# Two-layer token mixer: windowed pooling layer, then top-k indexed causal attention

A Trainium2 kernel in Tile, and a series of changes to it. Each change is traced through the code, then its result is given.

The kernel runs 512 tokens through a pooling layer and an attention layer, each with a conditioned norm, and finishes with a last norm. Weights arrive in `unit` tiles by DMA in the order of `plan`, and each is split into a rounded high half and a remainder, so every product with them is three TensorE matmuls accumulating in PSUM. `bank()` deals accumulators over four `acc` and three `att` slots in a cycle of seven, `bank4()` uses `acc` alone, and `misc()` has one slot of its own. Side work waits in the queues `hot` and `bg`, which `step` pops between weight units so that VectorE and ScalarE work is issued among the matmuls. Semaphores are generated from the recorded accesses, and a tile's slot passes on once all accessors of its former tenant have finished.

## The kernel

This version passes the check below.

~~~python
from collections import deque
from contextlib import ExitStack
import concourse.bass as bass
import concourse.tile as tile
from concourse import mybir
from concourse._compat import with_exitstack
from concourse.masks import make_identity
F32 = mybir.dt.float32
F32R = mybir.dt.float32r
I32 = mybir.dt.int32
AF = mybir.ActivationFunctionType
OP = mybir.AluOpType
PSUM = bass.MemoryType.PSUM
DRAM = bass.MemoryType.DRAM
D = 2048
T = 512
KT = D // 128
EPS = 1e-6
HEADS = 16
IHEADS = 16
TOP_K = 128
ATTN_SCALE = 128 ** -0.5
IDX_SCALE = (16 ** -0.5) * (64 ** -0.5)
NEG = -1e30
GONE = -3e38
IW = 368
LOOK = 2
NH0 = 2
NH1 = 1
TWO_PI = 6.283185307179586
MAGIC = 12582912.0
C1 = 6.28125
C2 = 0.00193500518798828125
C3 = TWO_PI - C1 - C2
FREQ32 = [1.0, 0.44036659598350525, 0.1939227432012558, 0.08539710193872452,
          0.03760603070259094, 0.016560440883040428, 0.007292664609849453,
          0.0032114461064338684, 0.0014142135623842478, 0.0006227724370546639,
          0.00027424818836152554, 0.00012076973507646471, 5.3182957344688475e-05,
          2.34199997066753e-05, 1.0313385246263351e-05, 4.541670477919979e-06]
FREQ16 = [1.0, 0.1939227432012558, 0.03760603070259094, 0.007292664609849453,
          0.0014142135623842478, 0.00027424818836152554, 5.3182957344688475e-05,
          1.0313385246263351e-05]
@with_exitstack
def trunk(ctx, tc, xT, cols, crow, pos, modT, win, wgrp, wout0, widx, wgate, wqkv, wout1, out):
    nc = tc.nc
    mm = nc.tensor.matmul
    cp = ctx.enter_context(tc.tile_pool(name="cp", bufs=1))
    hp = ctx.enter_context(tc.tile_pool(name="hp", bufs=1))
    wp = ctx.enter_context(tc.tile_pool(name="wp", bufs=2))
    tp = ctx.enter_context(tc.tile_pool(name="tp", bufs=1))
    dp = ctx.enter_context(tc.tile_pool(name="dp", bufs=1, space=DRAM))
    ps = ctx.enter_context(tc.tile_pool(name="ps", bufs=1, space=PSUM))
    turn = [0]
    def bank4():
        return ps.tile([128, 512], F32, name="acc", tag="acc", bufs=4)
    def att():
        return ps.tile([128, 512], F32, name="att", tag="att", bufs=3)
    def misc():
        return ps.tile([128, 512], F32, name="misc", tag="misc", bufs=1)
    def bank():
        turn[0] += 1
        return bank4() if turn[0] % 7 < 4 else att()
    def tmp(shape=(128, 528)):
        return tp.tile(list(shape), F32, name="tmp", tag="tmp", bufs=4)
    cl = cp.tile([128, 160], F32, name="cl")
    ng, mb_ = cl[:, 0:32], cl[:, 32:128]
    pscale, fg = cl[:, 128:144], cl[:, 144:160]
    ones = cp.tile([128, 128], F32, name="ones")
    nc.gpsimd.memset(ones, 1.0)
    ident = cp.tile([128, 128], F32, name="ident")
    make_identity(nc, ident)
    b1 = cp.tile([128, 2, KT], F32, name="b1")
    Ac = cp.tile([128, 2, KT], F32, name="Ac")
    Bc = cp.tile([128, 2, KT], F32, name="Bc")
    Gc = cp.tile([128, 2, KT], F32, name="Gc")
    acc = cp.tile([128, T], F32, name="acc")
    rbc = cp.tile([128, T], F32, name="rbc")
    corr = cp.tile([128, 4, 16], F32, name="corr")
    for g in range(4):
        w = 2 << g
        for t in range(w - 1):
            nc.gpsimd.memset(corr[:, g, t:t + 1], w / (t + 1.0))
    bg = deque()
    done = set()
    hot = deque()
    debt = [0.0]
    def step(n=1, nhot=1):
        for _ in range(nhot):
            if hot:
                hot.popleft()()
        debt[0] += n() if callable(n) else n
        while debt[0] >= 1.0:
            debt[0] -= 1.0
            if bg:
                bg.popleft()()
    def drain():
        while hot:
            hot.popleft()()
        while bg:
            bg.popleft()()
    def ensure(label):
        while label not in done:
            bg.popleft()()
    def unit(src, w):
        st = wp.tile([128, 2, w], F32, name="st", tag="st", bufs=3)
        nc.sync.dma_start(st, src)
        wh = wp.tile([128, 2, w], F32R, name="wh", tag="wh", bufs=3)
        nc.scalar.copy(wh, st)
        wl = wp.tile([128, 2, w], F32R, name="wl", tag="wl", bufs=3)
        nc.vector.tensor_tensor(wl, st, wh.bitcast(F32), op=OP.subtract)
        return wh, wl
    groups = [(0, 1), (1, 3), (3, 6), (6, 8)]
    chunks = [0, 1, 4, 2, 5, 3, 6, 7]
    plan = [(win[c, kp], 512) for k0, k1 in groups for c in chunks for kp in range(k0, k1)]
    plan += [(wgrp[g, kp], 512) for g in range(4) for kp in range(2)]
    plan += [(wout0[c, kp], 512) for c in (0, 1, 2, 3, 2, 3) for kp in range(8)]
    plan += [(widx[c, kp], IW) for c in (0, 1, 0, 1, 2) for kp in range(8)]
    plan += [(wgate[c, kp], 512) for c in range(4) for kp in range(8)]
    plan += [(wqkv[h, kp], 384) for h in range(HEADS) for kp in range(8)]
    plan += [(wout1[c, kp], 512) for c in (0, 1, 2, 3, 3) for kp in range(8)]
    ready = deque()
    def prefetch(n):
        while plan and len(ready) < n:
            ready.append(unit(*plan.pop(0)))
    def next_unit():
        prefetch(LOOK + 1)
        return ready.popleft()
    def split(hi, lo, src):
        nc.scalar.copy(hi, src)
        nc.vector.tensor_tensor(lo, src, hi.bitcast(F32), op=OP.subtract)
    def gemm_t(kps, rhs, new_bank, evac, t0=0, t1=T, nstep=1, nhot=1, mid={}):
        banks = []
        for n, kp in enumerate(kps):
            wh, wl = next_unit()
            for m in range(4):
                if n == 0:
                    banks.append(new_bank())
                o = banks[m][:, 0:t1 - t0]
                for kk in range(2):
                    rh, rl = rhs(2 * kp + kk)
                    ms = slice(m * 128, m * 128 + 128)
                    first = n == 0 and kk == 0
                    last = n == len(kps) - 1 and kk == 1
                    mm(o, wh[:, kk, ms], rh[:, t0:t1], start=first, stop=False)
                    mm(o, wh[:, kk, ms], rl[:, t0:t1], start=False, stop=False)
                    mm(o, wl[:, kk, ms], rh[:, t0:t1], start=False, stop=last)
                if n == len(kps) - 1:
                    evac(m, o)
            if n in mid:
                mid[n]()
            step(nstep, nhot)
    def gemm_n(w, tts, new_bank, evac, nstep=0, nhot=0, mid={}):
        banks = {}
        for kp in range(8):
            wh, wl = next_unit()
            for tt in tts:
                if kp == 0:
                    banks[tt] = new_bank()
                o = banks[tt][:, 0:w]
                ts = slice(tt * 128, tt * 128 + 128)
                for kk in range(2):
                    hi, lo = hT[2 * kp + kk]
                    mm(o, hi[:, ts], wh[:, kk, :], start=kp == 0 and kk == 0, stop=False)
                    mm(o, hi[:, ts], wl[:, kk, :], start=False, stop=False)
                    mm(o, lo[:, ts], wh[:, kk, :], start=False, stop=kp == 7 and kk == 1)
                if kp == 7:
                    evac(tt, o)
            if kp in mid:
                mid[kp]()
            step(nstep, nhot)
    def mod_sum(mp, i, row, dst):
        st = mp.tile([128, D], F32, name="ms", tag="ms", bufs=3)
        nc.sync.dma_start(st, modT[i, row])
        nc.vector.scalar_tensor_tensor(st, st, 1.0, cell["cb"], op0=OP.mult, op1=OP.mult, accum_out=dst)
    def mod_shift(mp, i, j):
        def run():
            s = cp.tile([128, 1], F32, name="msum", tag="msum", bufs=4)
            mod_sum(mp, i, j, s)
            nc.vector.tensor_tensor(Bc[:, i, j:j + 1], s, mb_[:, 48 * i + j:48 * i + j + 1], op=OP.add)
        return run
    def mod_scale(mp, i, j, after=None):
        def run():
            s = cp.tile([128, 1], F32, name="msum", tag="msum", bufs=4)
            mod_sum(mp, i, 16 + j, s)
            nc.vector.scalar_tensor_tensor(Ac[:, i, j:j + 1], s, b1[:, i, j:j + 1],
                                           ng[:, 16 * i + j:16 * i + j + 1], op0=OP.add, op1=OP.mult)
            if after:
                after()
        return run
    def mod_gate(mp, i, j):
        def run():
            s = cp.tile([128, 1], F32, name="msum", tag="msum", bufs=4)
            mod_sum(mp, i, 32 + j, s)
            c0 = 48 * i + 32 + j
            nc.vector.tensor_tensor(Gc[:, i, j:j + 1], s, mb_[:, c0:c0 + 1], op=OP.add)
            done.add(("g", i, j))
        return run
    cell = {}
    def cond_rows(pool, rows):
        cr = rows()
        nc.sync.dma_start(cr, crow)
        cb = pool.tile([128, D], F32, name="cb")
        for q in range(4):
            p = bank()
            mm(p, ones[0:1, :], cr[:, 512 * q:512 * q + 512], start=True, stop=True)
            nc.scalar.activation(cb[:, 512 * q:512 * q + 512], p, AF.Silu)
        cell["cb"] = cb
    def norm_r(t0, t1):
        nb = (t1 - t0) // 128
        p = misc()
        for j in range(nb):
            mm(p[:, j:j + 1], acc[:, t0 + j * 128:t0 + j * 128 + 128], ones[:, 0:1], start=True, stop=True)
        s = tp.tile([128, 4, 4], F32, name="nrm", tag="nrm", bufs=2)
        v, r, u, iv = (s[:, a, 0:nb] for a in range(4))
        nc.vector.tensor_scalar(v, p[:, 0:nb], 1.0 / D, EPS, op0=OP.mult, op1=OP.add)
        nc.vector.reciprocal(iv, v)
        nc.scalar.activation(r, iv, AF.Sqrt)
        nc.gpsimd.tensor_tensor(u, r, r, op=OP.mult)
        nc.gpsimd.tensor_tensor(u, u, v, op=OP.mult)
        nc.gpsimd.tensor_scalar(u, u, -0.5, 1.5, op0=OP.mult, op1=OP.add)
        nc.gpsimd.tensor_tensor(r, r, u, op=OP.mult)
        return r
    def norm_b(r, t0, t1):
        p2 = misc()
        for j in range((t1 - t0) // 128):
            nc.tensor.transpose(p2[:, j * 128:j * 128 + 128], r[:, j:j + 1].to_broadcast([128, 128]), ident)
        nc.scalar.copy(rbc[:, t0:t1], p2[:, 0:t1 - t0])
    def add_square(x_ap, t0, t1, first, new=None, to=None):
        a = acc if to is None else to
        if first:
            nc.scalar.activation(a[:, t0:t1], x_ap, AF.Square)
        else:
            sq = new() if new else tmp()
            nc.scalar.activation(sq[:, 0:t1 - t0], x_ap, AF.Square)
            nc.vector.tensor_tensor(a[:, t0:t1], a[:, t0:t1], sq[:, 0:t1 - t0], op=OP.add)
    hT = {}
    def hslots(k):
        return (hp.tile([128, T], F32R, name=f"hi{k}", tag=f"hi{k}"),
                hp.tile([128, T], F32R, name=f"lo{k}", tag=f"lo{k}"))
    def make_h(i, k, x_ap, t0, t1):
        n = t1 - t0
        t = tmp()
        nc.vector.scalar_tensor_tensor(t[:, 0:n], x_ap, Ac[:, i, k:k + 1], rbc[:, t0:t1],
                                       op0=OP.mult, op1=OP.mult)
        if t0 == 0:
            hT[k] = hslots(k)
        hi, lo = hT[k]
        nc.scalar.activation(hi[:, t0:t1], t[:, 0:n], AF.Identity, bias=Bc[:, i, k:k + 1])
        nc.vector.scalar_tensor_tensor(lo[:, t0:t1], t[:, 0:n], Bc[:, i, k:k + 1],
                                       hi[:, t0:t1].bitcast(F32), op0=OP.add, op1=OP.subtract)
    x1d = dp.tile([KT, 128, T], F32, name="x1d")
    x1s = {}
    es = ExitStack()
    pp = es.enter_context(tc.tile_pool(name="pp", bufs=1))
    em = ExitStack()
    ml = em.enter_context(tc.tile_pool(name="ml", bufs=1))
    cond_rows(ml, lambda: ml.tile([1, D], F32, name="cr", tag="ms", bufs=3))
    nc.sync.dma_start(cl, cols)
    for i in range(2):
        nc.vector.tensor_scalar(b1[:, i, :], mb_[:, 48 * i + 16:48 * i + 32], 1.0, None, op0=OP.add)
    mod_scale(ml, 0, 0)()
    acc2 = hp.tile([128, T], F32, name="acc2", tag="lo0")
    xs = []
    for k in range(KT):
        x_t = hp.tile([128, T], F32, name=f"x{k}", tag=f"hi{k}")
        nc.sync.dma_start(x_t, xT[k])
        add_square(x_t, 0, T, k < 2, lambda: hp.tile([128, T], F32, name=f"sq{k}", tag=f"lo{k}"),
                   to=(acc, acc2)[k % 2])
        xs.append(x_t)
    nc.vector.tensor_tensor(acc, acc, acc2, op=OP.add)
    mod_shift(ml, 0, 0)()
    prefetch(1)
    norm_b(norm_r(0, T), 0, T)
    def mk(k):
        return lambda: (make_h(0, k, xs[k], 0, T), done.add(("h", k)))
    mk(0)()
    for k in range(1, KT):
        bg.append(mod_shift(ml, 0, k))
        bg.append(mod_scale(ml, 0, k, after=mk(k)))
    for k in range(KT):
        bg.append(mod_gate(ml, 0, k))
    for k in range(KT):
        bg.append(mod_shift(ml, 1, k))
        bg.append(mod_scale(ml, 1, k))
    def trig(freq, name):
        h = len(freq)
        fr = ml.tile([128, h], F32, name=name + "f")
        for j, f in enumerate(freq):
            nc.gpsimd.memset(fr[:, j:j + 1], f)
        cs = cp.tile([128, 4, 2 * h], F32, name=name + "c")
        sn = cp.tile([128, 4, 2 * h], F32, name=name + "s")
        ang = ml.tile([128, 3, 4, h], F32, name=name + "a")
        a, n, b = ang[:, 0], ang[:, 1], ang[:, 2]
        for tt in range(4):
            nc.vector.tensor_scalar(a[:, tt, :], fr, posf[:, tt:tt + 1], None, op0=OP.mult)
        nc.vector.tensor_scalar(n, a, 1.0 / TWO_PI, MAGIC, op0=OP.mult, op1=OP.add)
        nc.vector.tensor_scalar(n, n, -MAGIC, None, op0=OP.add)
        for cst in (C1, C2, C3):
            nc.vector.scalar_tensor_tensor(a, n, -cst, a, op0=OP.mult, op1=OP.add)
        nc.vector.tensor_scalar(a, a, 3.1415925, -3.1415925, op0=OP.min, op1=OP.max)
        nc.scalar.activation(sn[:, :, h:2 * h], a, AF.Sin)
        nc.vector.tensor_scalar(sn[:, :, 0:h], sn[:, :, h:2 * h], -1.0, None, op0=OP.mult)
        nc.vector.tensor_scalar(n, a, -1.0, None, op0=OP.mult)
        nc.vector.tensor_tensor(b, a, n, op=OP.max)
        nc.vector.tensor_scalar(b, b, -1.0, TWO_PI / 4, op0=OP.mult, op1=OP.add)
        nc.scalar.activation(cs[:, :, 0:h], b, AF.Sin)
        nc.vector.tensor_copy(cs[:, :, h:2 * h], cs[:, :, 0:h])
        return cs, sn
    rot = {}
    posf = cp.tile([128, 4], F32, name="posf")
    def load_pos():
        posi = hp.tile([128, 4], I32, name="posi", tag="lo4")
        nc.sync.dma_start(posi, pos)
        nc.vector.tensor_copy(posf, posi)
    pv, pg = {}, {}
    pace = lambda: 1.0 if ("h", KT - 1) not in done else 0.35
    def pool_item(mt):
        g = mt // 4
        w = 2 << g
        def run():
            v = pv[mt]
            a, src = v, v
            s = 1
            n = 0
            while s < w:
                b = tmp((128, 528))
                lo = 2 * s - 1
                nc.vector.tensor_tensor(b[:, lo:528], a[:, lo:528], a[:, lo - s:528 - s], op=OP.add)
                a = b
                s *= 2
                n += 1
            nc.vector.tensor_tensor(a[:, 16:15 + w], a[:, 16:15 + w], corr[:, g, 0:w - 1], op=OP.mult)
            nc.vector.scalar_tensor_tensor(v[:, 16:528], a[:, 16:528], 1.0 / w, v[:, 16:528],
                                           op0=OP.mult, op1=OP.subtract)
            done.add(("pool", mt))
        return run
    for gi, (k0, k1) in enumerate(groups):
        if gi == 2:
            hot.append(load_pos)
            bg.append(lambda: rot.update(a=trig(FREQ32, "ra")))
            bg.append(lambda: rot.update(i=trig(FREQ16, "ri")))
        for c in chunks:
            def evac(m, o, c=c, gi=gi):
                mt = 4 * c + m
                if c < 4:
                    if gi == 0:
                        pv[mt] = pp.tile([128, 528], F32, name=f"pv{mt}", tag=f"pv{mt}")
                        nc.gpsimd.memset(pv[mt][:, 0:16], 0.0)
                        nc.scalar.copy(pv[mt][:, 16:528], o)
                    else:
                        nc.vector.tensor_tensor(pv[mt][:, 16:528], pv[mt][:, 16:528], o, op=OP.add)
                    if gi == len(groups) - 1:
                        hot.append(pool_item(mt))
                else:
                    mt -= 16
                    if gi == 0:
                        pg[mt] = pp.tile([128, T], F32, name=f"pg{mt}", tag=f"pg{mt}")
                        nc.scalar.copy(pg[mt], o)
                    else:
                        nc.vector.tensor_tensor(pg[mt], pg[mt], o, op=OP.add)
                    if gi == len(groups) - 1:
                        nc.scalar.activation(pg[mt], pg[mt], AF.Silu)
            for k in range(2 * k0, 2 * k1):
                if k:
                    ensure(("h", k))
            gemm_t(range(k0, k1), lambda k: hT[k], bank, evac, nstep=pace)
    yT = {}
    while hot:
        hot.popleft()()
    for g in range(4):
        pooled = {}
        for kk in range(4):
            k = 4 * g + kk
            hi, lo = hslots(k)
            split(hi, lo, pv[k][:, 16:528])
            pooled[kk] = (hi, lo)
        def evac(m, o, g=g):
            mt = 4 * g + m
            y = tmp((128, T))
            nc.vector.scalar_tensor_tensor(y, o, pscale[:, mt:mt + 1], pg[mt], op0=OP.mult, op1=OP.mult)
            yh = pp.tile([128, T], F32R, name=f"yh{mt}", tag=f"pv{mt}")
            yl = pp.tile([128, T], F32R, name=f"yl{mt}", tag=f"pg{mt}")
            split(yh, yl, y)
            yT[mt] = (yh, yl)
        gemm_t(range(2), lambda k: pooled[k], bank, evac, nstep=1)
    def out_evac(i, c, t0, t1, keep):
        def evac(m, o):
            mt = 4 * c + m
            if ("g", i, mt) not in done:
                ensure(("g", i, mt))
            xr = tp.tile([128, T], F32, name="xr", tag="xr", bufs=2)
            n = t1 - t0
            nc.sync.dma_start(xr[:, 0:n], (xT if i == 0 else x1d)[mt][:, t0:t1])
            dst = keep(mt, t0, t1)
            nc.vector.scalar_tensor_tensor(dst, o, Gc[:, i, mt:mt + 1], xr[:, 0:n], op0=OP.mult, op1=OP.add)
            if i == 0:
                nc.sync.dma_start(x1d[mt][:, t0:t1], dst)
            add_square(dst, t0, t1, mt == 0)
            if i == 1:
                nc.scalar.activation(dst, dst, AF.Copy, scale=fg[:, mt:mt + 1])
        return evac
    def keep0(mt, t0, t1):
        if mt < 12:
            return tmp((128, T))[:, 0:t1 - t0]
        if t0 == 0:
            x1s[mt] = xp.tile([128, T], F32, name=f"x1s{mt}", tag=f"x1s{mt}")
        return x1s[mt][:, t0:t1]
    for c in range(2):
        gemm_t(range(8), lambda k: yT[k], bank, out_evac(0, c, 0, T, keep0), nstep=2.0)
    drain()
    em.close()
    xp = es.enter_context(tc.tile_pool(name="xp", bufs=1))
    def h1_item(k, t0, t1):
        def run():
            if k < 12:
                xr = xp.tile([128, 256], F32, name="xh", tag="xh", bufs=8)
                nc.sync.dma_start(xr, x1d[k][:, t0:t1])
                make_h(1, k, xr, t0, t1)
            else:
                make_h(1, k, x1s[k][:, t0:t1], t0, t1)
        return run
    def h1_hooks(t0, t1):
        cell = {}
        def first():
            cell["r"] = norm_r(t0, t1)
        def second():
            norm_b(cell["r"], t0, t1)
            hot.extend(h1_item(k, t0, t1) for k in range(KT))
        return first, second
    a0, b0 = h1_hooks(0, 256)
    a1, b1_ = h1_hooks(256, T)
    for t0, hooks in ((0, {}), (256, {0: a0, 2: b0})):
        for c in (2, 3):
            gemm_t(range(8), lambda k: yT[k], bank, out_evac(0, c, t0, t0 + 256, keep0), t0, t0 + 256,
                   nstep=0, nhot=NH0, mid=hooks if c == 2 else {})
    early = []
    for c in range(2):
        gemm_n(IW, (0, 1), bank, lambda tt, o, c=c: early.append((tt, c, o)), nhot=NH1,
               mid={1: a1, 4: b1_} if c == 0 else {})
    while hot:
        hot.popleft()()
    es.close()
    (cosa, sina), (cosi, sini) = rot["a"], rot["i"]
    def rope(pool, tag, x, cs, sn, shape, h):
        bc = lambda t: t[:, :, None, :].to_broadcast(shape[:3] + [t.shape[-1]])
        nel = shape[1] * shape[2]
        t1 = pool.tile([128, nel, 2 * h], F32, name="rt1", tag=tag + "1").rearrange("p (a b) c -> p a b c", a=shape[1])
        t2 = pool.tile([128, nel, 2 * h], F32, name="rt2", tag=tag + "2").rearrange("p (a b) c -> p a b c", a=shape[1])
        nc.vector.tensor_tensor(t1, x, bc(cs), op=OP.mult)
        nc.vector.tensor_tensor(t2[:, :, :, 0:h], x[:, :, :, h:2 * h], bc(sn[:, :, 0:h]), op=OP.mult)
        nc.vector.tensor_tensor(t2[:, :, :, h:2 * h], x[:, :, :, 0:h], bc(sn[:, :, h:2 * h]), op=OP.mult)
        nc.vector.tensor_tensor(x, t1, t2, op=OP.add)
    ac = ctx.enter_context(tc.tile_pool(name="ac", bufs=1))
    dmask = ac.tile([128, 128], F32, name="dmask")
    nc.gpsimd.memset(dmask, 0.0)
    nc.gpsimd.affine_select(out=dmask, in_=dmask, compare_op=OP.is_ge, fill=NEG, base=0,
                            pattern=[[-1, 128]], channel_multiplier=1)
    mbias = [dmask] + [ac.tile([128, (q + 1) * 128], F32, name=f"mbias{q}") for q in range(1, 4)]
    ey = ExitStack()
    yp = ey.enter_context(tc.tile_pool(name="yp", bufs=1))
    es = ExitStack()
    ip = es.enter_context(tc.tile_pool(name="ip", bufs=1))
    inat = ip.tile([128, 4, 3 * IW], F32, name="inat")
    for tt, c, o in early:
        nc.scalar.copy(inat[:, tt, c * IW:(c + 1) * IW], o)
    for c, tts in ((0, (2, 3)), (1, (2, 3)), (2, (0, 1, 2, 3))):
        gemm_n(IW, tts, bank,
               lambda tt, o, c=c: nc.scalar.copy(inat[:, tt, c * IW:(c + 1) * IW], o))
    ki = inat[:, :, 0:64]
    rope(ip, "rk", inat[:, :, 0:64].rearrange("p t (o d) -> p t o d", o=1)[:, :, :, 0:16], cosi, sini, [128, 4, 1, 16], 8)
    rope(ip, "rq", inat[:, 1:4, 80:1104].rearrange("p t (o d) -> p t o d", o=16)[:, :, :, 0:16],
         cosi[:, 1:4, :], sini[:, 1:4, :], [128, 3, 16, 16], 8)
    ki2 = ip.tile([128, 4, 128], F32, name="ki2")
    for s in range(2):
        nc.vector.tensor_copy(ki2[:, :, 64 * s:64 * s + 64], ki)
    wi = ip.tile([128, 4, 16], F32, name="wi")
    nc.vector.tensor_scalar(wi, inat[:, :, 64:80], IDX_SCALE, None, op0=OP.mult)
    kih = ip.tile([128, T], F32R, name="kih")
    kil = ip.tile([128, T], F32R, name="kil")
    def k_prep():
        p = att()
        for tt in range(4):
            nc.tensor.transpose(p[:, tt * 128:tt * 128 + 128], ki2[:, tt, :], ident)
        split(kih, kil, p)
    score = [None] + [ip.tile([128, (q + 1) * 128], F32, name=f"score{q}") for q in range(1, 4)]
    qs_ = {}
    def q_prep(h):
        p = misc()
        for tt in range(1, 4):
            nc.tensor.transpose(p[:, (tt - 1) * 128:tt * 128], iq2[h][:, tt - 1, :], ident)
        q = ip.tile([128, 384], F32R, name="qi", tag="qi", bufs=2)
        nc.scalar.copy(q, p[:, 0:384])
        nc.vector.tensor_tensor(q[64:128, :], p[64:128, 0:384], q[64:128, :].bitcast(F32), op=OP.subtract)
        qs_[h] = q
    iq2 = {}
    def q_dup(h):
        d = ip.tile([128, 3, 128], F32, name="iq2", tag="iq2", bufs=2)
        src = inat[:, 1:4, 80 + 64 * h:144 + 64 * h]
        nc.gpsimd.tensor_copy(d[:, :, 0:64], src)
        nc.gpsimd.tensor_copy(d[:, :, 64:128], src)
        iq2[h] = d
    def score_item(h):
        def run():
            if h + 2 < IHEADS:
                q_dup(h + 2)
            if h + 1 < IHEADS:
                q_prep(h + 1)
            q = qs_[h]
            for qb in range(1, 4):
                n = (qb + 1) * 128
                o = att()[:, 0:n]
                qs = slice((qb - 1) * 128, qb * 128)
                mm(o, q[:, qs], kih[:, 0:n], start=True, stop=False)
                mm(o, q[:, qs], kil[:, 0:n], start=False, stop=True)
                r = tmp()[:, 0:n]
                nc.scalar.activation(r, o, AF.Relu)
                sc = wi[:, qb, h:h + 1]
                if h == 0:
                    nc.vector.tensor_scalar(score[qb], r, sc, None, op0=OP.mult)
                else:
                    nc.vector.scalar_tensor_tensor(score[qb], r, sc, score[qb], op0=OP.mult, op1=OP.add)
        return run
    q_dup(0)
    q_dup(1)
    hot.append(lambda: (k_prep(), q_prep(0)))
    hot.extend(score_item(h) for h in range(IHEADS))
    def topk_items(qb):
        n = (qb + 1) * 128
        m8 = ip.tile([128, 8], F32, name=f"m8_{qb}")
        s = score[qb]
        def begin():
            nc.gpsimd.affine_select(out=s[:, qb * 128:n], in_=s[:, qb * 128:n], compare_op=OP.is_ge, fill=NEG,
                                    base=0, pattern=[[-1, 128]], channel_multiplier=1)
        def rnd():
            nc.vector.max(m8, s)
            nc.vector.match_replace(s, m8, s, GONE)
        def end():
            nc.vector.tensor_scalar(mbias[qb], s, -2e38, NEG, op0=OP.is_gt, op1=OP.mult)
            done.add(("mask", qb))
        return [begin] + [rnd] * (TOP_K // 8) + [end]
    for qb in range(1, 4):
        bg.extend(topk_items(qb))
    y = {}
    def gate_evac(c):
        def evac(m, o):
            mt = 4 * c + m
            y[mt] = yp.tile([128, T], F32, name=f"y{mt}")
            nc.scalar.activation(y[mt], o, AF.Silu)
        return evac
    for c in range(4):
        gemm_t(range(8), lambda k: hT[k], bank4, gate_evac(c), nstep=3.4 if c > 1 else 0)
    drain()
    es.close()
    es = ExitStack()
    ap = es.enter_context(tc.tile_pool(name="ap", bufs=1))
    def head_items(h, nat):
        x = nat.rearrange("p t (o d) -> p t o d", o=3)
        cell = {}
        items = []
        def prep():
            rope(ap, "rh", x[:, :, 0:2, 0:32], cosa, sina, [128, 4, 2, 32], 16)
            for s, nm in ((0, "q"), (1, "k")):
                p = att()
                for tt in range(4):
                    nc.tensor.transpose(p[:, tt * 128:tt * 128 + 128], x[:, tt, s, :], ident)
                a = ap.tile([128, T], F32R, name=nm + "h", tag=nm + "h", bufs=2)
                b = ap.tile([128, T], F32R, name=nm + "l", tag=nm + "l", bufs=2)
                split(a, b, p)
                cell[nm] = (a, b)
            vh = ap.tile([128, 4, 128], F32R, name="vh", tag="vh", bufs=2)
            vl = ap.tile([128, 4, 128], F32R, name="vl", tag="vl", bufs=2)
            split(vh, vl, x[:, :, 2, :])
            cell["v"] = (vh, vl)
            cell["ph"] = ap.tile([128, 4, T], F32R, name="ph", tag="ph")
            cell["pl"] = ap.tile([128, 4, T], F32R, name="pl", tag="pl")
        items.append(prep)
        def soft(qb):
            def run():
                n = (qb + 1) * 128
                (qh, ql), (kh, kl) = cell["q"], cell["k"]
                o = att()[:, 0:n]
                qs = slice(qb * 128, qb * 128 + 128)
                mm(o, qh[:, qs], kh[:, 0:n], start=True, stop=False)
                mm(o, qh[:, qs], kl[:, 0:n], start=False, stop=False)
                mm(o, ql[:, qs], kh[:, 0:n], start=False, stop=True)
                lg = ap.tile([128, n], F32, name="lg", tag="lg", bufs=3)
                st = ap.tile([128, 4], F32, name="stt", tag="stt", bufs=6)
                nc.vector.tensor_tensor_reduce(out=lg, in0=o, in1=mbias[qb], scale=1.0, scalar=GONE,
                                               op0=OP.add, op1=OP.max, accum_out=st[:, 0:1])
                nc.vector.tensor_scalar(st[:, 1:2], st[:, 0:1], -ATTN_SCALE, None, op0=OP.mult)
                nc.scalar.activation(lg, lg, AF.Exp, scale=ATTN_SCALE, bias=st[:, 1:2], accum_out=st[:, 2:3])
                nc.vector.reciprocal(st[:, 3:4], st[:, 2:3])
                nc.vector.tensor_scalar(lg, lg, st[:, 3:4], None, op0=OP.mult)
                cell["p", qb] = lg
            return run
        def trans(qb):
            def run():
                n = (qb + 1) * 128
                lg = cell["p", qb]
                p = att()
                for sb in range(qb + 1):
                    nc.tensor.transpose(p[:, sb * 128:sb * 128 + 128], lg[:, sb * 128:sb * 128 + 128], ident)
                qs = slice(qb * 128, qb * 128 + 128)
                split(cell["ph"][:, 0:qb + 1, qs], cell["pl"][:, 0:qb + 1, qs],
                      p[:, 0:n].rearrange("p (a b) -> p a b", b=128))
            return run
        def pvs():
            o = misc()
            vh, vl = cell["v"]
            ph, pl = cell["ph"], cell["pl"]
            for sb in range(4):
                r = slice(sb * 128, T)
                mm(o[:, r], vh[:, sb, :], ph[:, sb, r], start=sb == 0, stop=False)
                mm(o[:, r], vh[:, sb, :], pl[:, sb, r], start=False, stop=False)
                mm(o[:, r], vl[:, sb, :], ph[:, sb, r], start=False, stop=sb == 3)
            nc.vector.tensor_tensor(y[h], o, y[h], op=OP.mult)
        items += [soft(0), soft(1), lambda: (soft(2)(), trans(0)()), lambda: (soft(3)(), trans(1)()),
                  trans(2), trans(3), pvs]
        return items
    for h in range(HEADS):
        nat = ap.tile([128, 4, 384], F32, name="nat", tag="nat", bufs=1)
        gemm_n(384, (0, 1, 2, 3), bank4,
               lambda tt, o, nat=nat: nc.scalar.copy(nat[:, tt, :], o), nstep=1)
        drain()
        bg.extend(head_items(h, nat))
    yT = {}
    def y_split(k):
        yT[k] = hslots(k)
        split(yT[k][0], yT[k][1], y[k])
    for k in range(KT - 1):
        y_split(k)
    bg.append(lambda: y_split(KT - 1))
    early = []
    gemm_t(range(8), lambda k: yT[k], bank4, lambda m, o: early.append((m, o)), nstep=2)
    drain()
    es.close()
    ey.close()
    es = ExitStack()
    op_ = es.enter_context(tc.tile_pool(name="op", bufs=1))
    x2 = [op_.tile([128, T], F32, name=f"x2_{k}") for k in range(KT)]
    def keep1(mt, t0, t1):
        return x2[mt][:, t0:t1]
    bg.append(lambda: cond_rows(op_, lambda: op_.tile([1, D], F32, name="cr", tag="ms", bufs=3)))
    for k in range(4):
        bg.append(mod_gate(op_, 1, k))
    for m, o in early:
        nc.scalar.copy(x2[m], o)
        bg.append(lambda m=m: out_evac(1, 0, 0, T, keep1)(m, x2[m]))
    for k in range(4, KT):
        bg.append(mod_gate(op_, 1, k))
    for c in range(1, 3):
        gemm_t(range(8), lambda k: yT[k], bank, out_evac(1, c, 0, T, keep1), nstep=1)
    fin = {}
    def fin_r(t0):
        fin[t0] = norm_r(t0, t0 + 256)
    def fin_item(t0, tt, hf):
        def run():
            r = fin[t0]
            f = op_.tile([128, 1024], F32, name="fin", tag="fin", bufs=3)
            c0 = t0 + tt * 128
            for q in range(2):
                p = bank()
                for kk in range(4):
                    k = 8 * hf + 4 * q + kk
                    nc.tensor.transpose(p[:, kk * 128:kk * 128 + 128], x2[k][:, c0:c0 + 128], ident)
                dst = f[:, q * 512:q * 512 + 512]
                if q == 0:
                    nc.scalar.activation(dst, p, AF.Copy, scale=r[:, tt:tt + 1])
                else:
                    nc.vector.tensor_scalar(dst, p, r[:, tt:tt + 1], None, op0=OP.mult)
            nc.sync.dma_start(out[c0:c0 + 128, hf * 1024:hf * 1024 + 1024], f)
        return run
    def fin_items(t0):
        return [fin_item(t0, tt, hf) for tt in range(2) for hf in range(2)]
    gemm_t(range(8), lambda k: yT[k], bank, out_evac(1, 3, 0, 256, keep1), 0, 256, nstep=0)
    gemm_t(range(8), lambda k: yT[k], bank, out_evac(1, 3, 256, T, keep1), 256, T, nstep=0,
           mid={0: lambda: fin_r(0), 2: lambda: hot.extend(fin_items(0))})
    fin_r(256)
    hot.extend(fin_items(256))
    drain()
    es.close()
def kernel(x, c, positions, norm_g, mod_w, mod_b, pool_w_in, pool_w_grp, pool_scale, pool_w_out,
           attn_w_in, attn_w_out, final_g):
    import numpy as np
    import concourse.bacc as bacc
    from concourse.bass_utils import run_bass_kernel_spmd
    A = lambda a: np.asarray(a)
    x, c, positions, norm_g, mod_w, mod_b = map(A, (x, c, positions, norm_g, mod_w, mod_b))
    pool_w_in, pool_w_grp, pool_scale, pool_w_out = map(A, (pool_w_in, pool_w_grp, pool_scale, pool_w_out))
    attn_w_in, attn_w_out, final_g = map(A, (attn_w_in, attn_w_out, final_g))
    def col(v):
        return v.reshape(-1, 128).T
    def units(w, cw):
        k, n = w.shape
        return w.reshape(k // 256, 2, 128, n // cw, cw).transpose(3, 0, 2, 1, 4)
    wa = attn_w_in[0]
    qkv = wa[:, :6144].reshape(8, 2, 128, 3, 16, 128).transpose(4, 0, 2, 1, 3, 5)
    widx = np.concatenate([wa[:, 9216:9296], wa[:, 8192:9216]], axis=1)
    ins = {
        "xT": x[0].T.reshape(16, 128, 512),
        "cols": np.concatenate([col(norm_g), col(mod_b), col(pool_scale[0]), col(final_g)], axis=1),
        "crow": c,
        "pos": positions[0].reshape(4, 128).T,
        "modT": mod_w.transpose(0, 2, 1).reshape(2, 48, 128, 2048),
        "win": units(pool_w_in[0], 512),
        "wgrp": np.stack([units(pool_w_grp[0, g], 512)[0] for g in range(4)]),
        "wout0": units(pool_w_out[0], 512),
        "widx": units(widx, IW),
        "wgate": units(wa[:, 6144:8192], 512),
        "wqkv": qkv.reshape(16, 8, 128, 2, 384),
        "wout1": units(attn_w_out[0], 512),
    }
    ins = {k: np.ascontiguousarray(v) for k, v in ins.items()}
    nc = bacc.Bacc("TRN2", target_bir_lowering=False, num_devices=1,
                   dynamic_dma_scratch_size=1024)
    aps = {k: nc.dram_tensor(k, v.shape, mybir.dt.from_np(v.dtype), kind="ExternalInput").ap()
           for k, v in ins.items()}
    o = nc.dram_tensor("out", (T, D), F32, kind="ExternalOutput").ap()
    with tile.TileContext(nc) as tc:
        trunk(tc, **aps, out=o)
    r = run_bass_kernel_spmd(nc, [ins], core_ids=[0]).results[0]["out"]
    return r.reshape(1, T, D)
~~~

## The check

Each version is built for the chip and then run in the instruction-level simulator with its race detector on. The run must end, and the outputs must be finite and agree with the reference within bounds. A version can fail by a data race (a PSUM bank conflict among them), a semaphore race, a deadlock, NaN or inf, wrong values, a read of memory that it has not written, or a refusal by the build. The simulator fills memory that was never written with NaN and refuses most reads of bytes that still belong to an earlier tile. Tile gives a tile its slot at its first write; tiles of one tag take their slots in the order in which the code first writes them, while other ready work may be reordered; a deadlock over slots is found when the kernel is built.

## Change 1, to the kernel above

~~~diff
--- before.py
+++ after.py
@@ -27,6 +27,7 @@
 LOOK = 2
 NH0 = 2
 NH1 = 1
+NH2 = 1
 TWO_PI = 6.283185307179586
 MAGIC = 12582912.0
 C1 = 6.28125
@@ -114,7 +115,9 @@
     plan = [(win[c, kp], 512) for k0, k1 in groups for c in chunks for kp in range(k0, k1)]
     plan += [(wgrp[g, kp], 512) for g in range(4) for kp in range(2)]
     plan += [(wout0[c, kp], 512) for c in (0, 1, 2, 3, 2, 3) for kp in range(8)]
-    plan += [(widx[c, kp], IW) for c in (0, 1, 0, 1, 2) for kp in range(8)]
+    plan += [(widx[0, kp], IW) for kp in range(8)]
+    plan += [(wgate[0, kp], 512) for kp in range(8)]
+    plan += [(widx[c, kp], IW) for c in range(3) for kp in range(8)]
     plan += [(wgate[c, kp], 512) for c in range(4) for kp in range(8)]
     plan += [(wqkv[h, kp], 384) for h in range(HEADS) for kp in range(8)]
     plan += [(wout1[c, kp], 512) for c in (0, 1, 2, 3, 3) for kp in range(8)]
@@ -149,20 +152,21 @@
             if n in mid:
                 mid[n]()
             step(nstep, nhot)
-    def gemm_n(w, tts, new_bank, evac, nstep=0, nhot=0, mid={}):
+    def gemm_n(w, tts, new_bank, evac, nstep=0, nhot=0, mid={}, w0=None):
         banks = {}
         for kp in range(8):
             wh, wl = next_unit()
             for tt in tts:
                 if kp == 0:
                     banks[tt] = new_bank()
-                o = banks[tt][:, 0:w]
+                n = w0 if w0 and tt == 0 else w
+                o = banks[tt][:, 0:n]
                 ts = slice(tt * 128, tt * 128 + 128)
                 for kk in range(2):
                     hi, lo = hT[2 * kp + kk]
-                    mm(o, hi[:, ts], wh[:, kk, :], start=kp == 0 and kk == 0, stop=False)
-                    mm(o, hi[:, ts], wl[:, kk, :], start=False, stop=False)
-                    mm(o, lo[:, ts], wh[:, kk, :], start=False, stop=kp == 7 and kk == 1)
+                    mm(o, hi[:, ts], wh[:, kk, 0:n], start=kp == 0 and kk == 0, stop=False)
+                    mm(o, hi[:, ts], wl[:, kk, 0:n], start=False, stop=False)
+                    mm(o, lo[:, ts], wh[:, kk, 0:n], start=False, stop=kp == 7 and kk == 1)
                 if kp == 7:
                     evac(tt, o)
             if kp in mid:
@@ -433,10 +437,9 @@
         for c in (2, 3):
             gemm_t(range(8), lambda k: yT[k], bank, out_evac(0, c, t0, t0 + 256, keep0), t0, t0 + 256,
                    nstep=0, nhot=NH0, mid=hooks if c == 2 else {})
-    early = []
-    for c in range(2):
-        gemm_n(IW, (0, 1), bank, lambda tt, o, c=c: early.append((tt, c, o)), nhot=NH1,
-               mid={1: a1, 4: b1_} if c == 0 else {})
+    early, early_g = [], []
+    gemm_n(IW, (0, 1), bank, lambda tt, o: early.append((tt, o)), nhot=NH1, mid={1: a1, 4: b1_}, w0=64)
+    gemm_t(range(8), lambda k: hT[k], bank, lambda m, o: early_g.append((m, o)), 0, 256, nstep=0, nhot=NH2)
     while hot:
         hot.popleft()()
     es.close()
@@ -461,11 +464,15 @@
     es = ExitStack()
     ip = es.enter_context(tc.tile_pool(name="ip", bufs=1))
     inat = ip.tile([128, 4, 3 * IW], F32, name="inat")
-    for tt, c, o in early:
-        nc.scalar.copy(inat[:, tt, c * IW:(c + 1) * IW], o)
-    for c, tts in ((0, (2, 3)), (1, (2, 3)), (2, (0, 1, 2, 3))):
-        gemm_n(IW, tts, bank,
-               lambda tt, o, c=c: nc.scalar.copy(inat[:, tt, c * IW:(c + 1) * IW], o))
+    for tt, o in early:
+        n = o.shape[-1]
+        nc.scalar.copy(inat[:, tt, 0:n], o)
+    y = {}
+    for m, o in early_g:
+        y[m] = yp.tile([128, T], F32, name=f"y{m}")
+        nc.scalar.activation(y[m][:, 0:256], o, AF.Silu)
+    for c, tts in ((0, (2, 3)), (1, (1, 2, 3)), (2, (1, 2, 3))):
+        gemm_n(IW, tts, bank, lambda tt, o, c=c: nc.scalar.copy(inat[:, tt, c * IW:(c + 1) * IW], o))
     ki = inat[:, :, 0:64]
     rope(ip, "rk", inat[:, :, 0:64].rearrange("p t (o d) -> p t o d", o=1)[:, :, :, 0:16], cosi, sini, [128, 4, 1, 16], 8)
     rope(ip, "rq", inat[:, 1:4, 80:1104].rearrange("p t (o d) -> p t o d", o=16)[:, :, :, 0:16],
@@ -474,7 +481,7 @@
     for s in range(2):
         nc.vector.tensor_copy(ki2[:, :, 64 * s:64 * s + 64], ki)
     wi = ip.tile([128, 4, 16], F32, name="wi")
-    nc.vector.tensor_scalar(wi, inat[:, :, 64:80], IDX_SCALE, None, op0=OP.mult)
+    nc.vector.tensor_scalar(wi[:, 1:4, :], inat[:, 1:4, 64:80], IDX_SCALE, None, op0=OP.mult)
     kih = ip.tile([128, T], F32R, name="kih")
     kil = ip.tile([128, T], F32R, name="kil")
     def k_prep():
@@ -540,15 +547,16 @@
         return [begin] + [rnd] * (TOP_K // 8) + [end]
     for qb in range(1, 4):
         bg.extend(topk_items(qb))
-    y = {}
-    def gate_evac(c):
+    def gate_evac(c, t0):
         def evac(m, o):
             mt = 4 * c + m
-            y[mt] = yp.tile([128, T], F32, name=f"y{mt}")
-            nc.scalar.activation(y[mt], o, AF.Silu)
+            if mt not in y:
+                y[mt] = yp.tile([128, T], F32, name=f"y{mt}")
+            nc.scalar.activation(y[mt][:, t0:T], o, AF.Silu)
         return evac
     for c in range(4):
-        gemm_t(range(8), lambda k: hT[k], bank4, gate_evac(c), nstep=3.4 if c > 1 else 0)
+        t0 = 256 if c == 0 else 0
+        gemm_t(range(8), lambda k: hT[k], bank4, gate_evac(c, t0), t0, T, nstep=3.4 if c > 1 else 0)
     drain()
     es.close()
     es = ExitStack()
~~~

The early pass over tokens 0 to 255 now computes chunk 0 of the index projection, 64 columns wide for token tile 0, and gate chunk 0, and the later passes cover what remains. Two things are to be checked: whether every reader of `inat` takes only columns 0:64 of token tile 0, and whether the six banks held in `early` and `early_g` stay unclaimed until they are copied out.

In the early call token tile 0 has `n` = 64 and tile 1 has 368, and `n = o.shape[-1]` sizes each copy, so `inat[:, 0, 0:64]` and `inat[:, 1, 0:368]` are written. The later products fill 0:368 of tiles 2 and 3, then 368:736 and 736:1104 of tiles 1 to 3. The "rk" rope and `ki2` stay inside columns 0:64; the "rq" rope, `wi` and `q_dup` all take `1:4` on the tile axis. Nothing reads tile 0 past column 63.

Before the early pass `bank()` has run 4 + 128 + 16 + 8 + 16 = 172 times. Calls 173 and 174 fall on `att`, 175 to 178 on `acc`: two of three slots and four of four. Until the copies nothing else takes an `acc` or `att` slot: the `hot` items use no PSUM, and the norm hooks use `misc`. Calls 179 and 180 follow both copy loops, so any slot they wait for is freed by a copy already issued. `y[0]` to `y[3]` get columns 0:256 here and 256:512 from `gate_evac(0, 256)`. The later index products bring the count to 186, so in the last layer output chunk 1 holds two `att` and two `acc` slots (calls 187 to 190), and the four banks of `cond_rows` (calls 191 to 194) pass through the other two `acc` slots and the third `att` slot without waiting for chunk 1.

Verdict: it passes the check.

Result: the version passed the check.

## Change 2, on top of change 1

~~~diff
--- before.py
+++ after.py
@@ -547,16 +547,15 @@
         return [begin] + [rnd] * (TOP_K // 8) + [end]
     for qb in range(1, 4):
         bg.extend(topk_items(qb))
-    def gate_evac(c, t0):
+    y = {}
+    def gate_evac(c):
         def evac(m, o):
             mt = 4 * c + m
-            if mt not in y:
-                y[mt] = yp.tile([128, T], F32, name=f"y{mt}")
-            nc.scalar.activation(y[mt][:, t0:T], o, AF.Silu)
+            y[mt] = yp.tile([128, T], F32, name=f"y{mt}")
+            nc.scalar.activation(y[mt], o, AF.Silu)
         return evac
     for c in range(4):
-        t0 = 256 if c == 0 else 0
-        gemm_t(range(8), lambda k: hT[k], bank4, gate_evac(c, t0), t0, T, nstep=3.4 if c > 1 else 0)
+        gemm_t(range(8), lambda k: hT[k], bank4, gate_evac(c), nstep=3.4 if c > 1 else 0)
     drain()
     es.close()
     es = ExitStack()
~~~

The gate loop again computes all four chunks over the full token range, into a fresh `y` dictionary, while the early half-width gate tiles are still written. Two things are to be checked: whether each second `y{m}` tile in `yp` can take the slot of the earlier tile of that name, and whether `gate_evac` fills all `T` columns of every `y` tile that `pvs` reads.

`yp` is opened with `bufs=1`, and a tile's default tag lets the two tiles called `y0` share one slot, likewise `y1` to `y3`. The first tile of each name has a single access, the `AF.Silu` into `y[m][:, 0:256]`. After `y = {}` no name leads to it, so it has no reader. That write depends only on an early bank whose product is finished, and on nothing issued later. The slot is therefore released before the second tile's first write, in `gate_evac` at the last unit of chunk 0, and no circle can form.

`gemm_t` is now called with its default `t0=0, t1=T`, so `o` is 512 columns wide and `nc.scalar.activation(y[mt], o, AF.Silu)` fills the whole tile. Chunks 0 to 3 times `m` 0 to 3 give 16 tiles. `pvs` looks up `y` when it runs, which is after the rebinding, and reads `y[h]` for `h` 0 to 15. `plan` still lists one early `wgate[0]` pass and then all four chunks, which is what the products consume.

Verdict: it passes the check.

Result: the version passed the check.

## Change 3, on top of change 1

~~~diff
--- before.py
+++ after.py
@@ -481,7 +481,7 @@
     for s in range(2):
         nc.vector.tensor_copy(ki2[:, :, 64 * s:64 * s + 64], ki)
     wi = ip.tile([128, 4, 16], F32, name="wi")
-    nc.vector.tensor_scalar(wi[:, 1:4, :], inat[:, 1:4, 64:80], IDX_SCALE, None, op0=OP.mult)
+    nc.vector.tensor_scalar(wi, inat[:, :, 64:80], IDX_SCALE, None, op0=OP.mult)
     kih = ip.tile([128, T], F32R, name="kih")
     kil = ip.tile([128, T], F32R, name="kil")
     def k_prep():
~~~

The scaling that produces `wi` now covers all four token tiles in place of tiles 1 to 3. Two things are to be checked: whether `score_item` takes from `wi` only values derived from the finished index projection, and whether `inat[:, 0, 64:80]` has been written by the time the `tensor_scalar` reads it.

`score_item` loops `for qb in range(1, 4)` and takes `sc = wi[:, qb, h:h + 1]`, so it uses tiles 1 to 3 of `wi`. Their sources are `inat[:, 1, 64:80]`, from the 368-column early copy, and `inat[:, 2:4, 64:80]`, from the chunk 0 product. Both are issued ahead of the `tensor_scalar`. The first place holds.

For token tile 0 the early call has `w0=64`, so its copy ends at column 63. The later products run over `(2, 3)`, `(1, 2, 3)` and `(1, 2, 3)`; none includes tile 0. The "rk" rope writes back only columns 0:16. So `inat[:, 0, 64:80]` has no writer at all.

`inat` lives in `ip`, which is opened after `es.close()` ended `pp`. The unwritten bytes still belong to an earlier tile there, and the read of `inat[:, :, 64:80]` touches them. That read is refused. On a chip the product would land in `wi[:, 0, :]`, which nothing uses, so only the simulator's rule is broken.

Verdict: it reads memory that it has not written, or goes out of bounds.

Result: the version read memory that it had not written, or went out of bounds.

~~~text
RuntimeError: Attempt to read data for sbuf tensor inat_5882 (id: 995) accessed memory that's potentially conflicting with
  - yl6_3127 (line 386, id: 512)
~~~

## Change 4, on top of change 1

~~~diff
--- before.py
+++ after.py
@@ -25,9 +25,11 @@
 GONE = -3e38
 IW = 368
 LOOK = 2
-NH0 = 2
+NH0 = 1
 NH1 = 1
 NH2 = 1
+NS = 3.4
+NC = 1
 TWO_PI = 6.283185307179586
 MAGIC = 12582912.0
 C1 = 6.28125
@@ -115,8 +117,8 @@
     plan = [(win[c, kp], 512) for k0, k1 in groups for c in chunks for kp in range(k0, k1)]
     plan += [(wgrp[g, kp], 512) for g in range(4) for kp in range(2)]
     plan += [(wout0[c, kp], 512) for c in (0, 1, 2, 3, 2, 3) for kp in range(8)]
+    plan += [(wgate[0, kp], 512) for kp in range(8)]
     plan += [(widx[0, kp], IW) for kp in range(8)]
-    plan += [(wgate[0, kp], 512) for kp in range(8)]
     plan += [(widx[c, kp], IW) for c in range(3) for kp in range(8)]
     plan += [(wgate[c, kp], 512) for c in range(4) for kp in range(8)]
     plan += [(wqkv[h, kp], 384) for h in range(HEADS) for kp in range(8)]
@@ -438,8 +440,9 @@
             gemm_t(range(8), lambda k: yT[k], bank, out_evac(0, c, t0, t0 + 256, keep0), t0, t0 + 256,
                    nstep=0, nhot=NH0, mid=hooks if c == 2 else {})
     early, early_g = [], []
-    gemm_n(IW, (0, 1), bank, lambda tt, o: early.append((tt, o)), nhot=NH1, mid={1: a1, 4: b1_}, w0=64)
-    gemm_t(range(8), lambda k: hT[k], bank, lambda m, o: early_g.append((m, o)), 0, 256, nstep=0, nhot=NH2)
+    gemm_t(range(8), lambda k: hT[k], bank, lambda m, o: early_g.append((m, o)), 0, 256, nstep=0, nhot=NH1,
+           mid={0: a1, 2: b1_})
+    gemm_n(IW, (0, 1), bank, lambda tt, o: early.append((tt, o)), nhot=NH2, w0=64)
     while hot:
         hot.popleft()()
     es.close()
@@ -556,7 +559,7 @@
         return evac
     for c in range(4):
         t0 = 256 if c == 0 else 0
-        gemm_t(range(8), lambda k: hT[k], bank4, gate_evac(c, t0), t0, T, nstep=3.4 if c > 1 else 0)
+        gemm_t(range(8), lambda k: hT[k], bank4, gate_evac(c, t0), t0, T, nstep=NS if c > NC else 0)
     drain()
     es.close()
     es = ExitStack()
~~~

The early gate product now precedes the early index product and carries the hooks `a1` and `b1_`, `NH0` drops to 1, and two constants replace literals. Two things are to be checked: whether the first-half `h1_item` for every `k` is issued before the early `gemm_t` reads `hT[k]`, and whether the order of `plan` matches the order in which the products call `next_unit`.

`b0` puts 16 first-half items in `hot` at unit 2 of the chunk 2 product over tokens 256 to 511. With `NH0 = 1` that product pops one at each of units 2 to 7, six in all, and chunk 3 pops eight more, so `k` 0 to 13 are issued before the early `gemm_t`. Two remain. The step after its unit 0 pops `k` = 14 and the step after unit 1 pops `k` = 15; `b1_` appends the second-half items only at unit 2. `hT[14]` and `hT[15]` are first read at unit 7, by which time `make_h` has rebound both. The second-half items write columns 256:512, which neither early product reads, and `while hot:` issues the rest before any later product.

`plan` lists eight `wgate[0]` units, eight `widx[0]`, then `widx` 0 to 2 and `wgate` 0 to 3. The calls are the early `gemm_t`, the early `gemm_n`, three index products and four gate products: the same order, with matching widths 512 and `IW`. `NS` and `NC` hold the literals 3.4 and 1.

Verdict: it passes the check.

Result: the version passed the check.

## Change 5, on top of change 4

~~~diff
--- before.py
+++ after.py
@@ -474,17 +474,8 @@
     for m, o in early_g:
         y[m] = yp.tile([128, T], F32, name=f"y{m}")
         nc.scalar.activation(y[m][:, 0:256], o, AF.Silu)
-    for c, tts in ((0, (2, 3)), (1, (1, 2, 3)), (2, (1, 2, 3))):
-        gemm_n(IW, tts, bank, lambda tt, o, c=c: nc.scalar.copy(inat[:, tt, c * IW:(c + 1) * IW], o))
-    ki = inat[:, :, 0:64]
-    rope(ip, "rk", inat[:, :, 0:64].rearrange("p t (o d) -> p t o d", o=1)[:, :, :, 0:16], cosi, sini, [128, 4, 1, 16], 8)
-    rope(ip, "rq", inat[:, 1:4, 80:1104].rearrange("p t (o d) -> p t o d", o=16)[:, :, :, 0:16],
-         cosi[:, 1:4, :], sini[:, 1:4, :], [128, 3, 16, 16], 8)
     ki2 = ip.tile([128, 4, 128], F32, name="ki2")
-    for s in range(2):
-        nc.vector.tensor_copy(ki2[:, :, 64 * s:64 * s + 64], ki)
     wi = ip.tile([128, 4, 16], F32, name="wi")
-    nc.vector.tensor_scalar(wi[:, 1:4, :], inat[:, 1:4, 64:80], IDX_SCALE, None, op0=OP.mult)
     kih = ip.tile([128, T], F32R, name="kih")
     kil = ip.tile([128, T], F32R, name="kil")
     def k_prep():
@@ -492,6 +483,19 @@
         for tt in range(4):
             nc.tensor.transpose(p[:, tt * 128:tt * 128 + 128], ki2[:, tt, :], ident)
         split(kih, kil, p)
+    for c, tts in ((0, (2, 3)), (1, (1, 2, 3)), (2, (1, 2, 3))):
+        gemm_n(IW, tts, bank, lambda tt, o, c=c: nc.scalar.copy(inat[:, tt, c * IW:(c + 1) * IW], o),
+               mid={3: k_prep} if c == 1 else {})
+        if c == 0:
+            ki = inat[:, :, 0:64]
+            rope(ip, "rk", ki.rearrange("p t (o d) -> p t o d", o=1)[:, :, :, 0:16], cosi, sini, [128, 4, 1, 16], 8)
+            for s in range(2):
+                nc.vector.tensor_copy(ki2[:, :, 64 * s:64 * s + 64], ki)
+            nc.vector.tensor_scalar(wi[:, 1:4, :], inat[:, 1:4, 64:80], IDX_SCALE, None, op0=OP.mult)
+        else:
+            a, n = ((0, 10), (10, 6))[c - 1]
+            rope(ip, "rq", inat[:, 1:4, 80 + 64 * a:80 + 64 * (a + n)].rearrange("p t (o d) -> p t o d", o=n)[:, :, :, 0:16],
+                 cosi[:, 1:4, :], sini[:, 1:4, :], [128, 3, n, 16], 8)
     score = [None] + [ip.tile([128, (q + 1) * 128], F32, name=f"score{q}") for q in range(1, 4)]
     qs_ = {}
     def q_prep(h):
@@ -532,7 +536,7 @@
         return run
     q_dup(0)
     q_dup(1)
-    hot.append(lambda: (k_prep(), q_prep(0)))
+    hot.append(lambda: q_prep(0))
     hot.extend(score_item(h) for h in range(IHEADS))
     def topk_items(qb):
         n = (qb + 1) * 128
~~~

The index rope is split by chunk, and `k_prep` moves from the `hot` queue into the middle of the chunk 1 product. Two things are to be checked: whether each "rq" rope call covers only `inat` columns that the chunks so far have written, and whether `k_prep` can get an `att` slot while the banks of that product are still accumulating.

With `a, n` = 0, 10 the first "rq" call covers columns 80 to 720 of tiles 1 to 3, and chunks 0 and 1 have written 0:736 of those tiles, tile 1's first 368 through `early`. With 10, 6 the second covers 720 to 1104; columns 720:736 come from chunk 1 and 736:1104 from chunk 2. The two calls make 16 heads, each rotated once. Both use tags `rq1` and `rq2`, and the second takes the slots when the first's `tensor_tensor` into `x` is done.

Chunk 0 takes `bank()` calls 179 and 180, both on `att`, and copies them to `inat` at its last unit. Chunk 1 takes 181 on `att` and 182, 183 on `acc`. At unit 3 one `att` slot is held by an open sum and two are released, so `k_prep` has a slot. Its input `ki2` was filled for four tiles after chunk 0. `kih` and `kil` are thus written before `hot` starts with `q_prep(0)` and then the `score_item`s that read them.

Verdict: it passes the check.

Result: the version passed the check.

## Change 6, on top of change 4

~~~diff
--- before.py
+++ after.py
@@ -484,7 +484,7 @@
     for s in range(2):
         nc.vector.tensor_copy(ki2[:, :, 64 * s:64 * s + 64], ki)
     wi = ip.tile([128, 4, 16], F32, name="wi")
-    nc.vector.tensor_scalar(wi[:, 1:4, :], inat[:, 1:4, 64:80], IDX_SCALE, None, op0=OP.mult)
+    nc.vector.tensor_scalar(wi, inat[:, :, 64:80], IDX_SCALE, None, op0=OP.mult)
     kih = ip.tile([128, T], F32R, name="kih")
     kil = ip.tile([128, T], F32R, name="kil")
     def k_prep():
~~~

The `tensor_scalar` that fills `wi` is widened from token tiles 1 to 3 to all four token tiles. Two things are to be checked: whether columns 64:80 of `inat` are written for token tile 0 as well as for the others before this read, and whether the slices of `wi` that `score_item` uses keep their values.

The early index product runs over token tiles 0 and 1 with `w0=64`. For tile 0 `gemm_n` sets `n` to 64, and `nc.scalar.copy(inat[:, tt, 0:n], o)` writes columns 0:64. Tile 1 receives 0:368. Chunk 0 later covers tiles 2 and 3, and chunks 1 and 2 cover tiles 1 to 3, columns 368:1104. The "rk" rope rewrites columns 0:16. Columns 64:80 are therefore written for tiles 1, 2 and 3 and by no line for tile 0.

`inat` belongs to `ip`, opened after `es.close()` gave up `pp`, so its unwritten part still counts as an earlier tenant's. The `tensor_scalar` on `inat[:, :, 64:80]` reads 16 such columns, and that read is refused.

For the second place, `score_item` uses `wi[:, qb, h:h + 1]` with `qb` from 1 to 3. These come from written columns times `IDX_SCALE` and are unchanged. `wi[:, 0, :]` has no reader, so on a chip the stale product would harm nothing; only the simulator's rule is broken.

Verdict: it reads memory that it has not written, or goes out of bounds.

Result: the version read memory that it had not written, or went out of bounds.

~~~text
RuntimeError: Attempt to read data for sbuf tensor inat_5882 (id: 995) accessed memory that's potentially conflicting with
  - yl6_3127 (line 388, id: 512)
~~~

## Change 7, on top of change 2

~~~diff
--- before.py
+++ after.py
@@ -25,9 +25,11 @@
 GONE = -3e38
 IW = 368
 LOOK = 2
-NH0 = 2
+NH0 = 1
 NH1 = 1
 NH2 = 1
+NS = 3.4
+NC = 1
 TWO_PI = 6.283185307179586
 MAGIC = 12582912.0
 C1 = 6.28125
@@ -115,8 +117,8 @@
     plan = [(win[c, kp], 512) for k0, k1 in groups for c in chunks for kp in range(k0, k1)]
     plan += [(wgrp[g, kp], 512) for g in range(4) for kp in range(2)]
     plan += [(wout0[c, kp], 512) for c in (0, 1, 2, 3, 2, 3) for kp in range(8)]
+    plan += [(wgate[0, kp], 512) for kp in range(8)]
     plan += [(widx[0, kp], IW) for kp in range(8)]
-    plan += [(wgate[0, kp], 512) for kp in range(8)]
     plan += [(widx[c, kp], IW) for c in range(3) for kp in range(8)]
     plan += [(wgate[c, kp], 512) for c in range(4) for kp in range(8)]
     plan += [(wqkv[h, kp], 384) for h in range(HEADS) for kp in range(8)]
@@ -438,8 +440,9 @@
             gemm_t(range(8), lambda k: yT[k], bank, out_evac(0, c, t0, t0 + 256, keep0), t0, t0 + 256,
                    nstep=0, nhot=NH0, mid=hooks if c == 2 else {})
     early, early_g = [], []
-    gemm_n(IW, (0, 1), bank, lambda tt, o: early.append((tt, o)), nhot=NH1, mid={1: a1, 4: b1_}, w0=64)
-    gemm_t(range(8), lambda k: hT[k], bank, lambda m, o: early_g.append((m, o)), 0, 256, nstep=0, nhot=NH2)
+    gemm_t(range(8), lambda k: hT[k], bank, lambda m, o: early_g.append((m, o)), 0, 256, nstep=0, nhot=NH1,
+           mid={0: a1, 2: b1_})
+    gemm_n(IW, (0, 1), bank, lambda tt, o: early.append((tt, o)), nhot=NH2, w0=64)
     while hot:
         hot.popleft()()
     es.close()
~~~

The early gate product and its weights move ahead of the early index product, the hooks `a1` and `b1_` move with it, and `NH0` drops to 1. Two things are to be checked: whether `plan` lists weight units in the order the products consume them, and whether the first halves of `hT[14]` and `hT[15]` are issued before the early `gemm_t` reads them.

`plan` now holds, after the `wout0` passes, eight `wgate[0]` units of width 512, eight `widx[0]` units of width `IW`, then `widx` 0 to 2 and `wgate` 0 to 3. `next_unit` hands them out first in, first out. The callers are the early `gemm_t`, the early `gemm_n`, the three index products and four full gate products, so each product meets its own weights.

The hook `b0` queues 16 first-half items at unit 2 of a product with `nhot=NH0`. At one pop per unit, units 2 to 7 issue six and the chunk 3 product issues eight, which leaves `k` = 14 and 15. The early `gemm_t` pops one after unit 0 and one after unit 1, before `b1_` appends anything at unit 2. It calls `rhs(14)` and `rhs(15)` only at unit 7, and `lambda k: hT[k]` then returns the tiles `make_h` bound. `a1` reads `acc[:, 256:T]` after both products that finish it. Six second-half items are popped there, eight in `gemm_n`, and two by `while hot:`.

Verdict: it passes the check.

Result: the version passed the check.

## Change 8, on top of change 4

~~~diff
--- before.py
+++ after.py
@@ -474,17 +474,8 @@
     for m, o in early_g:
         y[m] = yp.tile([128, T], F32, name=f"y{m}")
         nc.scalar.activation(y[m][:, 0:256], o, AF.Silu)
-    for c, tts in ((0, (2, 3)), (1, (1, 2, 3)), (2, (1, 2, 3))):
-        gemm_n(IW, tts, bank, lambda tt, o, c=c: nc.scalar.copy(inat[:, tt, c * IW:(c + 1) * IW], o))
-    ki = inat[:, :, 0:64]
-    rope(ip, "rk", inat[:, :, 0:64].rearrange("p t (o d) -> p t o d", o=1)[:, :, :, 0:16], cosi, sini, [128, 4, 1, 16], 8)
-    rope(ip, "rq", inat[:, 1:4, 80:1104].rearrange("p t (o d) -> p t o d", o=16)[:, :, :, 0:16],
-         cosi[:, 1:4, :], sini[:, 1:4, :], [128, 3, 16, 16], 8)
     ki2 = ip.tile([128, 4, 128], F32, name="ki2")
-    for s in range(2):
-        nc.vector.tensor_copy(ki2[:, :, 64 * s:64 * s + 64], ki)
     wi = ip.tile([128, 4, 16], F32, name="wi")
-    nc.vector.tensor_scalar(wi[:, 1:4, :], inat[:, 1:4, 64:80], IDX_SCALE, None, op0=OP.mult)
     kih = ip.tile([128, T], F32R, name="kih")
     kil = ip.tile([128, T], F32R, name="kil")
     def k_prep():
@@ -492,6 +483,19 @@
         for tt in range(4):
             nc.tensor.transpose(p[:, tt * 128:tt * 128 + 128], ki2[:, tt, :], ident)
         split(kih, kil, p)
+    for c, tts in ((0, (2, 3)), (1, (1, 2, 3)), (2, (1, 2, 3))):
+        gemm_n(IW, tts, bank, lambda tt, o, c=c: nc.scalar.copy(inat[:, tt, c * IW:(c + 1) * IW], o),
+               mid={3: k_prep} if c == 1 else {})
+        if c == 0:
+            ki = inat[:, :, 0:64]
+            rope(ip, "rk", ki.rearrange("p t (o d) -> p t o d", o=1)[:, :, :, 0:16], cosi, sini, [128, 4, 1, 16], 8)
+            for s in range(2):
+                nc.vector.tensor_copy(ki2[:, :, 64 * s:64 * s + 64], ki)
+            nc.vector.tensor_scalar(wi[:, 1:4, :], inat[:, 1:4, 64:80], IDX_SCALE, None, op0=OP.mult)
+        else:
+            a, n = ((0, 10), (10, 6))[c - 1]
+            rope(ip, "rq", inat[:, 1:4, 80 + 64 * a:80 + 64 * (a + n)].rearrange("p t (o d) -> p t o d", o=n)[:, :, :, 0:16],
+                 cosi[:, 1:4, :], sini[:, 1:4, :], [128, 3, n, 16], 8)
     score = [None] + [ip.tile([128, (q + 1) * 128], F32, name=f"score{q}") for q in range(1, 4)]
     qs_ = {}
     def q_prep(h):
~~~

The index rope is split by chunk, and a `k_prep` call is added inside the chunk 1 product while the one in `hot` stays. Two things are to be checked: whether running `k_prep` twice leaves `kih` and `kil` correct and ordered before `score_item` reads them, and whether the added call finds an `att` slot that the open accumulation does not hold.

`ki2` receives its last write after chunk 0, when both copies from `ki` are issued; by then columns 0:64 of tiles 0 and 1 came from `early` and those of tiles 2 and 3 from chunk 0. The `k_prep` at unit 3 of chunk 1 and the one at the head of `hot` transpose the same `ki2`, and `split` writes equal values into the same `kih` and `kil`. Each `kil` is computed from the `kih` just written. The `hot` entry is followed by the `score_item`s, whose matmuls are the only readers outside `split`, and the recorded accesses put them behind the second write.

`bank()` stands at 178 after the early products. Chunk 0 takes calls 179 and 180 on `att`; its evacuations copy them out. Chunk 1 takes 181 on `att` and 182 and 183 on `acc`. The open accumulation thus holds one of three `att` slots, and the added call takes one of the two that chunk 0 left. By the time `hot` runs, the gate products draw from `bank4`, so `att` has no open sum.

Verdict: it passes the check.

Result: the version passed the check.

## Change 9, on top of change 4

~~~diff
--- before.py
+++ after.py
@@ -474,17 +474,8 @@
     for m, o in early_g:
         y[m] = yp.tile([128, T], F32, name=f"y{m}")
         nc.scalar.activation(y[m][:, 0:256], o, AF.Silu)
-    for c, tts in ((0, (2, 3)), (1, (1, 2, 3)), (2, (1, 2, 3))):
-        gemm_n(IW, tts, bank, lambda tt, o, c=c: nc.scalar.copy(inat[:, tt, c * IW:(c + 1) * IW], o))
-    ki = inat[:, :, 0:64]
-    rope(ip, "rk", inat[:, :, 0:64].rearrange("p t (o d) -> p t o d", o=1)[:, :, :, 0:16], cosi, sini, [128, 4, 1, 16], 8)
-    rope(ip, "rq", inat[:, 1:4, 80:1104].rearrange("p t (o d) -> p t o d", o=16)[:, :, :, 0:16],
-         cosi[:, 1:4, :], sini[:, 1:4, :], [128, 3, 16, 16], 8)
     ki2 = ip.tile([128, 4, 128], F32, name="ki2")
-    for s in range(2):
-        nc.vector.tensor_copy(ki2[:, :, 64 * s:64 * s + 64], ki)
     wi = ip.tile([128, 4, 16], F32, name="wi")
-    nc.vector.tensor_scalar(wi[:, 1:4, :], inat[:, 1:4, 64:80], IDX_SCALE, None, op0=OP.mult)
     kih = ip.tile([128, T], F32R, name="kih")
     kil = ip.tile([128, T], F32R, name="kil")
     def k_prep():
@@ -492,6 +483,19 @@
         for tt in range(4):
             nc.tensor.transpose(p[:, tt * 128:tt * 128 + 128], ki2[:, tt, :], ident)
         split(kih, kil, p)
+    for c, tts in ((0, (2, 3)), (1, (1, 2, 3)), (2, (1, 2, 3))):
+        gemm_n(IW, tts, bank4, lambda tt, o, c=c: nc.scalar.copy(inat[:, tt, c * IW:(c + 1) * IW], o),
+               mid={3: k_prep} if c == 1 else {})
+        if c == 0:
+            ki = inat[:, :, 0:64]
+            rope(ip, "rk", ki.rearrange("p t (o d) -> p t o d", o=1)[:, :, :, 0:16], cosi, sini, [128, 4, 1, 16], 8)
+            for s in range(2):
+                nc.vector.tensor_copy(ki2[:, :, 64 * s:64 * s + 64], ki)
+            nc.vector.tensor_scalar(wi[:, 1:4, :], inat[:, 1:4, 64:80], IDX_SCALE, None, op0=OP.mult)
+        else:
+            a, n = ((0, 10), (10, 6))[c - 1]
+            rope(ip, "rq", inat[:, 1:4, 80 + 64 * a:80 + 64 * (a + n)].rearrange("p t (o d) -> p t o d", o=n)[:, :, :, 0:16],
+                 cosi[:, 1:4, :], sini[:, 1:4, :], [128, 3, n, 16], 8)
     score = [None] + [ip.tile([128, (q + 1) * 128], F32, name=f"score{q}") for q in range(1, 4)]
     qs_ = {}
     def q_prep(h):
@@ -532,7 +536,7 @@
         return run
     q_dup(0)
     q_dup(1)
-    hot.append(lambda: (k_prep(), q_prep(0)))
+    hot.append(lambda: q_prep(0))
     hot.extend(score_item(h) for h in range(IHEADS))
     def topk_items(qb):
         n = (qb + 1) * 128
~~~

The three later index products take their banks from `bank4`, the rope is split by chunk, and `k_prep` moves into the chunk 1 product. Two things are to be checked: whether the four `acc` slots are released in time for the two, three and three banks these products claim, and whether `ki2` is complete for all four token tiles when `k_prep` transposes it.

Both copy loops empty the early banks before chunk 0, and each product's evacuations copy to `inat`, so two, three and three banks pass through the four `acc` slots. `ki2` is filled for all four tiles after chunk 0, ahead of `k_prep`. Both places hold.

`bank4` does not advance `turn`. It stands at 172 after the pooling output and 178 after the early products, and stays there until the last layer's output chunk 1. That product makes calls 179 to 182, residues 4, 5, 6, 0 modulo 7: three `att` and one `acc`. After its first unit `step` pops `cond_rows`, whose calls 183 to 186 have residues 1, 2, 3, 4: three `acc`, then `att`.

All three `att` slots are open accumulators of chunk 1. Each is released after `out_evac` reads it with `Gc`. `Gc` comes from `mod_gate`, whose `mod_sum` reads the whole of `cell["cb"]`. The last 512 columns of `cb` come from the fourth bank, which waits for an `att` slot. The circle closes.

Verdict: it deadlocks.

Result: the version deadlocked.

~~~text
DeadlockException: Deadlock detected!
Tile xr_14389 (needed by I-14390, InstDMACopy from kernel.py::399) is waiting for a slot of tag 'xr' (without tag= or offset=, a tile's tag is its name) of pool 'tp' (bufs=2); all of that tag's slots are held by xr_14335, xr_14370.
Tile ms_14266 (needed by I-14267, InstDMACopy from kernel.py::179) is waiting for a slot of tag 'ms' (without tag= or offset=, a tile's tag is its name) of pool 'op' (bufs=3); all of that tag's slots are held by cr_14150, ms_14196, ms_14231.
Tile att_14162 (needed by I-14163, InstMatmult from kernel.py::211) is waiting for a slot of tag 'att' (without tag= or offset=, a tile's tag is its name) of pool 'ps' (bufs=3); all of that tag's slots are held by att_14122, att_14129, att_14136.
[cut]
~~~
